# A change to a kernel

A Trainium2 kernel in Tile. Each change is traced through the code before it is run; then its result is given, and at the end why.

## The inputs

From the reference program:

~~~python
D_MODEL = 2048
BATCH = 1
SEQ = 512
DEPTH = 1
ML_HEADS = 8
ML_QK_DIM = D_MODEL // 2 // ML_HEADS
ML_V_DIM = D_MODEL // ML_HEADS
ML_QK_WIDTH = ML_HEADS * ML_QK_DIM
ML_WIDTH = ML_HEADS * ML_V_DIM
GATE_SOFTCAP = 15.0
DN_HEADS = 16
DN_HEAD_DIM = D_MODEL // DN_HEADS
DN_WIDTH = DN_HEADS * DN_HEAD_DIM
CONV_WIDTH = 4
CHUNK = 64
NORM_EPS = 1e-6
IN_SIZES = (ML_QK_WIDTH, ML_QK_WIDTH, ML_WIDTH, ML_WIDTH, ML_WIDTH, ML_HEADS, ML_HEADS,
            3 * DN_WIDTH, DN_WIDTH, DN_HEADS, DN_HEADS,
            D_MODEL, D_MODEL)
IN_DIM = sum(IN_SIZES)
OUT_DIM = ML_WIDTH + DN_WIDTH
kernel_name = "hybrid_mlstm_gdn_gated_merge"
_drawn_inputs = setup_inputs
def setup_inputs(seed: int = 0) -> dict:
    key = jax.random.key(seed)
    ks = jax.random.split(key, 13)
    x = jax.random.normal(ks[0], (BATCH, SEQ, D_MODEL), jnp.float32)
    norm_w = 1.0 + 0.05 * jax.random.normal(ks[1], (DEPTH, D_MODEL), jnp.float32)
    w_in = jax.random.normal(ks[2], (DEPTH, D_MODEL, IN_DIM), jnp.float32) * D_MODEL ** -0.5
    ml_i_bias = 0.1 * jax.random.normal(ks[3], (DEPTH, ML_HEADS), jnp.float32)
    ml_f_bias = 3.0 + 0.5 * jax.random.normal(ks[4], (DEPTH, ML_HEADS), jnp.float32)
    ml_norm_w = 1.0 + 0.05 * jax.random.normal(ks[5], (DEPTH, ML_WIDTH), jnp.float32)
    dn_conv_w = jax.random.normal(ks[6], (DEPTH, CONV_WIDTH, 3 * DN_WIDTH), jnp.float32) * CONV_WIDTH ** -0.5
    dn_a_log = jnp.log(jax.random.uniform(ks[7], (DEPTH, DN_HEADS), jnp.float32, 1.0, 16.0))
    dt = jnp.exp(jax.random.uniform(ks[8], (DEPTH, DN_HEADS), jnp.float32,
                                    math.log(1e-3), math.log(1e-1)))
    dn_dt_bias = dt + jnp.log(-jnp.expm1(-dt))
    dn_norm_w = 1.0 + 0.05 * jax.random.normal(ks[9], (DEPTH, DN_HEAD_DIM), jnp.float32)
    w_out = jax.random.normal(ks[10], (DEPTH, OUT_DIM, D_MODEL), jnp.float32) * OUT_DIM ** -0.5
    final_norm_w = 1.0 + 0.05 * jax.random.normal(ks[11], (D_MODEL,), jnp.float32)
    return {"x": x, "norm_w": norm_w, "w_in": w_in, "ml_i_bias": ml_i_bias,
            "ml_f_bias": ml_f_bias, "ml_norm_w": ml_norm_w, "dn_conv_w": dn_conv_w,
            "dn_a_log": dn_a_log, "dn_dt_bias": dn_dt_bias, "dn_norm_w": dn_norm_w,
            "w_out": w_out, "final_norm_w": final_norm_w}
def setup_inputs(seed=0):
    import zlib
    import numpy as np
    out = dict(_drawn_inputs(seed))
    spreads = {}
    factors = {'ml_i_bias': 64.0, 'ml_norm_w': 8.0, 'dn_norm_w': 4.613}
    for name, (base, spread) in spreads.items():
        noise = np.random.default_rng([zlib.crc32(name.encode()), seed]).standard_normal(out[name].shape)
        drawn = base * np.exp(spread * noise) if base else spread * noise
        out[name] = __import__('jax').numpy.asarray(drawn.astype(out[name].dtype))
    for name, factor in factors.items():
        out[name] = (out[name] * factor).astype(out[name].dtype)
    return out
~~~

## The kernel

This version passes the check below. Parts that the changes do not touch are left out, as marked.

~~~python
import math
from contextlib import ExitStack
import concourse.bass as bass
import concourse.tile as tile
from concourse import mybir
from concourse.masks import make_identity
from concourse._compat import with_exitstack
F32 = mybir.dt.float32
F32R = mybir.dt.float32r
AF = mybir.ActivationFunctionType
ALU = mybir.AluOpType
PSUM = mybir.MemoryType.PSUM if hasattr(mybir, "MemoryType") else bass.MemoryType.PSUM
DRAM = bass.MemoryType.DRAM
P = 128
S = 512
NC = S // P
D = 2048
KT = D // P
NB = 256
KP = 2
EPS = 1e-6
CAP = 15.0
MLH, DNH = 8, 16
ML_Q, ML_K, ML_V, ML_O, ML_Z = 0, 1024, 2048, 4096, 6144
ML_I = 8192
DN_Q, DN_K, DN_V, DN_Z = 8208, 10256, 12304, 14352
DN_B = 16400
GATE = 16432
BS = 32
NSYS = 32
UNITS = [("d", 0), ("d", 1), ("m", 0), ("d", 2), ("d", 3), ("m", 1),
         ("d", 4), ("d", 5), ("m", 2), ("d", 6), ("d", 7), ("m", 3)]
@with_exitstack
def hybrid_block(
    ctx: ExitStack,
    tc: tile.TileContext,
# ... lines 37 to 49 left out
):
    nc = tc.nc
    ctx.enter_context(tc.manual_schedule(engines={mybir.EngineType.PE}))
    V, A, G, T = nc.vector, nc.scalar, nc.gpsimd, nc.tensor
    cp = ctx.enter_context(tc.tile_pool(name="cp", bufs=1))
    wp = ctx.enter_context(tc.tile_pool(name="wp", bufs=4))
    dr = ctx.enter_context(tc.tile_pool(name="dr", bufs=1, space=DRAM))
    rows_d = dr.tile([32, S], F32, tag="rows", name="rows_d")
    h_d = dr.tile([2 * KT, P, S], F32, tag="hd", name="h_d")
    tg_d = dr.tile([NC, P, 2 * D], F32, tag="tgd", name="tg_d")
    ident = cp.tile([P, P], F32, tag="ident", name="ident")
    make_identity(nc, ident)
    ones2 = cp.tile([P, 2], F32, tag="ones2", name="ones2")
    G.memset(ones2, 1.0)
    convc = cp.tile([P, 192], F32, tag="convc", name="convc")
    normc = cp.tile([P, 33], F32, tag="normc", name="normc")
    bia = cp.tile([P, 48], F32, tag="bia", name="bia")
    def load_params(tp, psp):
        nr = tp.tile([33, P], F32, tag="prow", name="nrow")
# ... lines 69 to 73 left out
        for i in range(2):
            cr = tp.tile([96, P], F32, tag="crow", name=f"crow{i}", bufs=2)
# ... lines 76 to 81 left out
        pt = psp.tile([P, 512], F32, tag="wk", name="pprm")
# ... lines 83 to 86 left out
        V.tensor_scalar(out=normc[:, 16:32], in0=pt[:, 16:32], scalar1=0.25, scalar2=None, op0=ALU.mult)
        V.tensor_scalar(out=normc[:, 32:33], in0=pt[:, 32:33], scalar1=0.5, scalar2=None, op0=ALU.mult)
        V.tensor_scalar(out=convc, in0=pt[:, 64:256], scalar1=0.5, scalar2=None, op0=ALU.mult)
    def split_hi(hi, src):
        A.copy(hi, src)
    def split_lo(lo, src, hi):
        V.tensor_tensor(out=lo, in0=src, in1=hi.bitcast(F32), op=ALU.subtract)
    def load_w(ap, nk, ncol):
        with tc.high_priority(offset=4000):
            raw = wp.tile([P, nk, ncol], F32, tag="wr", name="wr")
            hi = wp.tile([P, nk, ncol], F32R, tag="wh", name="wh")
            lo = wp.tile([P, nk, ncol], F32R, tag="wl", name="wl")
            nc.sync.dma_start(raw, ap.rearrange("(k p) n -> p k n", p=P))
            split_hi(hi, raw)
            split_lo(lo, raw, hi)
        return hi, lo
    def win_piece(kt0, col0):
        return load_w(w_in[kt0 * P:(kt0 + KP) * P, col0:col0 + NB], KP, NB)
    clock = {"t": 0}
    active = []
    def start(gen, wait=0):
        active.append([gen, clock["t"] + wait])
    def tick():
        clock["t"] += 1
        for r in list(active):
            if r[1] <= clock["t"]:
                try:
                    r[1] = clock["t"] + (next(r[0]) or 2)
                except StopIteration:
                    active.remove(r)
    ups = ExitStack()
    up = ups.enter_context(tc.tile_pool(name="up", bufs=1, side="right"))
    uh = up.tile([P, KT, S], F32R, tag="uh", name="uh")
    ul = up.tile([P, KT, S], F32R, tag="ul", name="ul")
    pss = ctx.enter_context(ExitStack())
    psj = pss.enter_context(tc.tile_pool(name="psj", bufs=3, space=PSUM))
    psw = pss.enter_context(tc.tile_pool(name="psw", bufs=3, space=PSUM))
    pso = pss.enter_context(tc.tile_pool(name="pso", bufs=2, space=PSUM))
    def proj_cm(col0, before=None):
        ps = [psj.tile([P, S], F32, tag="pj", name="pj") for _ in range(2)]
        for kt0 in range(0, KT, KP):
            hi, lo = win_piece(kt0, col0)
            if before is not None:
                before(kt0)
            for j in range(2):
                for k in range(KP):
                    kt = kt0 + k
                    wsl = slice(j * P, (j + 1) * P)
                    T.matmul(ps[j], hi[:, k, wsl], uh[:, kt, :], start=(kt == 0), stop=False)
                    T.matmul(ps[j], hi[:, k, wsl], ul[:, kt, :], start=False, stop=False)
                    T.matmul(ps[j], lo[:, k, wsl], uh[:, kt, :], start=False, stop=(kt == KT - 1))
                tick()
        return ps
    def proj_tm(col0):
        ps = [psj.tile([P, 2, NB], F32, tag="pj", name="pjt") for _ in range(2)]
        for kt0 in range(0, KT, KP):
            hi, lo = win_piece(kt0, col0)
            for c in range(NC):
                for k in range(KP):
                    kt = kt0 + k
                    o = ps[c // 2][:, c % 2, :]
                    tsl = slice(c * P, (c + 1) * P)
                    T.matmul(o, uh[:, kt, tsl], hi[:, k, :], start=(kt == 0 and c % 2 == 0), stop=False,
                             skip_group_check=True)
                    T.matmul(o, uh[:, kt, tsl], lo[:, k, :], start=False, stop=False, skip_group_check=True)
                    T.matmul(o, ul[:, kt, tsl], hi[:, k, :], start=False, stop=(kt == KT - 1),
                             skip_group_check=True)
                if c % 2:
                    tick()
        return ps
    p0s = ExitStack()
    p0 = p0s.enter_context(tc.tile_pool(name="p0", bufs=1))
    xts = []
    for c in range(NC):
        xt = p0.tile([P, D], F32, tag=f"x{c}", name=f"xt{c}")
        nc.sync.dma_start(xt, x[c * P:(c + 1) * P, :])
        xts.append(xt)
    load_params(p0, psw)
    ss = p0.tile([P, NC], F32, tag="ss", name="ss")
    rs = p0.tile([P, NC], F32, tag="rs", name="rs")
    mhalf = cp.tile([P, NC], F32, tag="mhalf", name="mhalf")
    G.memset(mhalf, -0.5)
    half = cp.tile([P, 2, NC], F32, tag="half", name="half")
    G.memset(half, 0.5)
    for c in range(NC):
        jk = p0.tile([P, D], F32, tag="jk", name="jk")
        A.activation(jk, xts[c], AF.Square, accum_out=ss[:, c:c + 1])
        V.tensor_scalar(out=rs[:, c:c + 1], in0=ss[:, c:c + 1], scalar1=1.0 / D, scalar2=EPS,
                        op0=ALU.mult, op1=ALU.add)
        G.tensor_tensor(out=rs[:, c:c + 1], in0=rs[:, c:c + 1], in1=mhalf[:, c:c + 1], op=ALU.pow)
        V.tensor_scalar(out=xts[c], in0=xts[c], scalar1=rs[:, c:c + 1], scalar2=None, op0=ALU.mult)
    def make_u(kt):
        pool, tg = ((psw, "wk"), (pso, "o"))[kt % 2]
        pt = pool.tile([P, S], F32, tag=tg, name="put")
        for c in range(NC):
            T.transpose(pt[:, c * P:(c + 1) * P], xts[c][:, kt * P:(kt + 1) * P], ident)
        A.activation(uh[:, kt, :], pt, AF.Copy, scale=normc[:, kt:kt + 1])
        V.scalar_tensor_tensor(out=ul[:, kt, :], in0=pt, scalar=normc[:, kt:kt + 1],
                               in1=uh[:, kt, :].bitcast(F32), op0=ALU.mult, op1=ALU.subtract)
# ... lines 186 to 189 left out
    wk = wks.enter_context(tc.tile_pool(name="wkp", bufs=2))
    acol = cp.tile([P, NC, MLH], F32, tag="acol", name="acol")
    emcol = cp.tile([P, NC, MLH], F32, tag="emcol", name="emcol")
    ngam = cp.tile([P, NC, DNH], F32, tag="ngam", name="ngam")
    negeg = cp.tile([P, NC, DNH], F32, tag="negeg", name="negeg")
    beta = cp.tile([P, NC, DNH], F32, tag="beta", name="beta")
    def gates():
        wg = wk.tile([P, KT, 48], F32, tag="aq", name="wg", bufs=4)
        wgh = wk.tile([P, KT, 48], F32R, tag="aq", name="wgh", bufs=4)
        wgl = wk.tile([P, KT, 48], F32R, tag="aq", name="wgl", bufs=4)
# ... lines 200 to 204 left out
        pgt = psw.tile([P, NC, 48], F32, tag="wk", name="pgt")
# ... lines 206 to 211 left out
        sml = wk.tile([P, 10, NC, 24], F32, tag="big", name="sml", bufs=3)
        gt = wk.tile([P, NC, 48], F32, tag="big", name="gt", bufs=3)
# ... lines 214 to 216 left out
        V.tensor_scalar(out=beta, in0=tb, scalar1=0.5, scalar2=0.5, op0=ALU.mult, op1=ALU.add)
        cf = sml[:, 1, :, 0:16]
        V.tensor_tensor(out=cf, in0=gt[:, :, 0:16], in1=bia[:, 0:16].unsqueeze(1).to_broadcast([P, NC, 16]), op=ALU.add)
        A.activation(cf, cf, AF.Tanh, scale=1.0 / CAP)
        y, e, z, z2, sr, sp = (sml[:, i] for i in range(2, 8))
        V.tensor_scalar(out=y[:, :, 0:8], in0=cf[:, :, 8:16], scalar1=-CAP, scalar2=None, op0=ALU.mult)
        V.tensor_tensor(out=y[:, :, 8:24], in0=gt[:, :, 32:48], in1=bia[:, 32:48].unsqueeze(1).to_broadcast([P, NC, 16]), op=ALU.add)
        V.tensor_scalar(out=cf[:, :, 0:8], in0=cf[:, :, 0:8], scalar1=CAP, scalar2=None, op0=ALU.mult)
        V.scalar_tensor_tensor(out=e, in0=y, scalar=-1.0, in1=y, op0=ALU.mult, op1=ALU.max)
        A.activation(e, e, AF.Exp, scale=-1.0)
        V.tensor_scalar(out=z, in0=e, scalar1=2.0, scalar2=None, op0=ALU.add)
        V.reciprocal(z, z)
        V.tensor_tensor(out=z, in0=z, in1=e, op=ALU.mult)
        V.tensor_tensor(out=z2, in0=z, in1=z, op=ALU.mult)
        V.tensor_scalar(out=sr, in0=z2, scalar1=2.0 / 17.0, scalar2=2.0 / 15.0, op0=ALU.mult, op1=ALU.add)
# ... lines 232 to 234 left out
        V.tensor_tensor(out=sr, in0=sr, in1=z, op=ALU.mult)
        V.scalar_tensor_tensor(out=sp, in0=y, scalar=0.0, in1=sr, op0=ALU.max, op1=ALU.add)
        V.tensor_scalar(out=sp[:, :, 0:8], in0=sp[:, :, 0:8], scalar1=-1.0, scalar2=None, op0=ALU.mult)
        ea = sml[:, 8, 0, 0:16]
        A.activation(ea, bia[:, 16:32], AF.Exp)
        V.scalar_tensor_tensor(out=sp[:, :, 8:24], in0=sp[:, :, 8:24], scalar=-1.0,
                               in1=ea.unsqueeze(1).to_broadcast([P, NC, 16]), op0=ALU.mult, op1=ALU.mult)
        yield 10
        pri = psw.tile([P, S], F32, tag="wk", name="pri")
        prf = psw.tile([P, S], F32, tag="wk", name="prf")
        prg = pso.tile([P, S], F32, tag="o", name="prg")
# ... lines 246 to 250 left out
        def row(n, name, tag="g"):
            return wk.tile([n, S], F32, tag=tag, name=name, bufs=2 if tag in ("ke", "dm") else 4)
# ... lines 253 to 258 left out
        G.memset(msk.rearrange("p (c t) -> p c t", t=P)[:, :, 0:1], 0.0)
        br, mr, gam = row(MLH, "br"), row(MLH, "mr"), row(DNH, "gam", "dm")
        V.tensor_tensor_scan(out=gam, data0=msk, data1=gr, initial=0.0, op0=ALU.mult, op1=ALU.add)
        nc.scalar.dma_start(rows_d[16:32, :], gam)
        V.tensor_tensor_scan(out=br, data0=msk[0:MLH, :], data1=fr, initial=0.0, op0=ALU.mult, op1=ALU.add)
        V.tensor_tensor_scan(out=mr, data0=fr, data1=ir, initial=0.0, op0=ALU.add, op1=ALU.max)
        nr, iw, ar, er = row(MLH, "nr", "ke"), row(MLH, "iw", "vn"), row(MLH, "ar", "vn"), row(MLH, "er", "vn")
        V.tensor_tensor(out=nr, in0=br, in1=mr, op=ALU.subtract)
        V.tensor_tensor(out=ar, in0=ir, in1=br, op=ALU.subtract)
        A.activation(er, mr, AF.Exp, scale=-1.0)
        A.activation(iw[:, 0:P], nr[:, 0:P], AF.Exp)
        for c in range(1, NC):
            A.activation(iw[:, c * P:(c + 1) * P], nr[:, c * P:(c + 1) * P], AF.Exp, bias=mr[:, c * P - 1:c * P])
        nc.scalar.dma_start(rows_d[0:8, :], nr)
        nc.scalar.dma_start(rows_d[8:16, :], iw)
        yield 6
        pc = psw.tile([P, NC, 32], F32, tag="wk", name="pc")
        for c in range(NC):
            tsl = slice(c * P, (c + 1) * P)
            T.transpose(pc[:, c, 16:32], gam[:, tsl], ident[0:DNH, 0:DNH])
            T.transpose(pc[:, c, 0:8], ar[:, tsl], ident[0:MLH, 0:MLH])
            T.transpose(pc[:, c, 8:16], er[:, tsl], ident[0:MLH, 0:MLH])
        A.activation(negeg, pc[:, :, 16:32], AF.Exp)
        V.tensor_scalar(out=ngam, in0=pc[:, :, 16:32], scalar1=-1.0, scalar2=None, op0=ALU.mult)
        V.tensor_scalar(out=negeg, in0=negeg, scalar1=-1.0, scalar2=None, op0=ALU.mult)
        V.tensor_copy(acol, pc[:, :, 0:8])
        V.tensor_copy(emcol, pc[:, :, 8:16])
    NYP, NTB = 2, 2
    yps, tbs, tas = [], [], []
    for i in range(NYP):
        t = wk.tile([P, S + 3], F32, tag=f"yp{i}", name=f"yp{i}", bufs=1)
        G.memset(t[:, 0:3], 0.0)
        yps.append(t)
    for i in range(NTB):
        t = wk.tile([P, NC, P], F32, tag=f"tb{i}", name=f"tb{i}", bufs=1)
        G.memset(t, 0.0)
        tbs.append(t)
        t = wk.tile([64, NC, 64], F32, tag=f"ta{i}", name=f"ta{i}", bufs=1)
        G.memset(t, 0.0)
        tas.append(t)
    cnt = {"yp": 0, "tb": 0}
    def row_bcast(r, name):
        t = wk.tile([P, NC, P], F32, tag="rb", name=name, bufs=3)
        G.dma_start(t.rearrange("p c t -> p (c t)"), rows_d[r, :].partition_broadcast(P))
        return t
    def bc(col, n):
        return col.unsqueeze(2).to_broadcast([P, NC, n])
    def conv_silu(ps, ct, dst):
        yp = yps[cnt["yp"] % NYP]
        cnt["yp"] += 1
        A.copy(yp[:, 3:S + 3], ps)
        V.tensor_scalar(out=dst, in0=yp[:, 3:S + 3], scalar1=convc[:, 144 + ct:145 + ct], scalar2=None, op0=ALU.mult)
        for j in (2, 1, 0):
            V.scalar_tensor_tensor(out=dst, in0=yp[:, j:j + S], scalar=convc[:, 48 * j + ct:48 * j + ct + 1], in1=dst,
                                   op0=ALU.mult, op1=ALU.add)
        th = wk.tile([P, S], F32, tag="th", name="th")
        A.activation(th, dst, AF.Tanh)
        V.scalar_tensor_tensor(out=dst, in0=th, scalar=1.0, in1=dst, op0=ALU.add, op1=ALU.mult)
    def silu2(ps, dst):
        th = wk.tile([P, S], F32, tag="th", name="thz")
        A.activation(th, ps, AF.Tanh, scale=0.5)
        V.scalar_tensor_tensor(out=dst, in0=th, scalar=1.0, in1=ps, op0=ALU.add, op1=ALU.mult)
    def dn_front(hs, kq, u):
        sqs = []
        for j in range(2):
            sq = wk.tile([P, 2, S], F32, tag="big", name="sq", bufs=3)
            A.activation(sq, kq[j], AF.Square)
            sqs.append(sq)
        yield 5
        pn = psw.tile([P, 2, NC, 2, 2], F32, tag="wk", name="pn")
        for j in range(2):
            for c in range(NC):
                for w in range(2):
                    T.matmul(pn[:, j, c, w, :], sqs[j][:, w, c * P:(c + 1) * P], ones2, start=True, stop=True)
        nk = wk.tile([P, 2, NC], F32, tag="nk", name="nk")
        cs = wk.tile([P, 2, NC], F32, tag="cs", name="cs")
        qe = wk.tile([P, 2, NC], F32, tag="qe", name="qe")
        rk = wk.tile([P, 2, NC], F32, tag="rk", name="rk")
        V.tensor_scalar(out=nk, in0=pn[:, :, :, 0, 0], scalar1=EPS, scalar2=None, op0=ALU.add)
        V.tensor_scalar(out=qe, in0=pn[:, :, :, 1, 0], scalar1=EPS, scalar2=EPS * P, op0=ALU.add, op1=ALU.mult)
        V.reciprocal(rk, nk)
        for j in range(2):
            V.tensor_tensor(out=cs[:, j, :], in0=rk[:, j, :], in1=beta[:, :, hs[j]], op=ALU.mult)
        G.tensor_tensor(out=nk, in0=nk, in1=half, op=ALU.pow)
        u.update(nk=nk, qe=qe)
        yield 1
        ld = dr.tile([2 * NC, 4, BS, BS], F32, tag="ld", name="ld", bufs=2)
        for j in range(2):
            h = hs[j]
            aq = wk.tile([P, NC, 2, P], F32, tag="aq", name="aq", bufs=4)
            dm, eg, ge = u["dm"][j]
            kec = wk.tile([P, NC], F32, tag="kec", name="kec", bufs=4)
            for c in range(NC):
                tsl = slice(c * P, (c + 1) * P)
                if c % 2 == 0:
                    pk = psw.tile([P, 2, 2, P], F32, tag="wk", name="pk")
                T.matmul(pk[:, c % 2, :, :], kq[j][:, 0, tsl], kq[j][:, :, tsl], start=True, stop=True)
                V.scalar_tensor_tensor(out=aq[:, c, :, :], in0=pk[:, c % 2, :, :], scalar=cs[:, j, c:c + 1],
                                       in1=dm[:, c, :].unsqueeze(1).to_broadcast([P, 2, P]),
                                       op0=ALU.mult, op1=ALU.mult)
                if c % 2:
                    yield 1
            qt = kq[j][:, 1, :].rearrange("p (c t) -> p c t", t=P)
            G.tensor_tensor(out=qt, in0=qt, in1=eg, op=ALU.mult)
            V.tensor_tensor(out=kec, in0=cs[:, j, :], in1=dm[:, :, P - 1], op=ALU.mult)
            for b in range(4):
                bs = slice(b * BS, (b + 1) * BS)
                G.dma_start(ld[j * NC:(j + 1) * NC, b, :, :].rearrange("c s t -> s c t"), aq[bs, :, 0, bs])
            u["pre"].append((aq, ge, qt, kec))
        ls = wk.tile([NSYS, BS, BS], F32, tag="big", name="ls", bufs=3)
        G.dma_start(ls, ld.rearrange("g b s t -> (g b) s t"))
        xi = wk.tile([NSYS, BS, BS], F32, tag="big", name="xi", bufs=3)
        xif = xi.rearrange("p t m -> p (t m)")
        G.memset(xif, 0.0)
        G.memset(xif[:, 0:BS * BS:BS + 1], 1.0)
        for i in range(BS - 1):
            n, m = BS - 1 - i, i + 1
            tmp = wk.tile([NSYS, 256], F32, tag="tmp", name="tmp")
            tv = tmp[:, 0:n * m].rearrange("p (a b) -> p a b", b=m)
            V.tensor_tensor(out=tv, in0=ls[:, i, i + 1:BS].unsqueeze(2).to_broadcast([NSYS, n, m]),
                            in1=xi[:, i, 0:m].unsqueeze(1).to_broadcast([NSYS, n, m]), op=ALU.mult)
            V.tensor_tensor(out=xi[:, i + 1:BS, 0:m], in0=xi[:, i + 1:BS, 0:m], in1=tv, op=ALU.subtract)
        xt = wk.tile([NSYS, BS, BS], F32, tag="big", name="xt", bufs=3)
        G.tensor_copy(xt, xi.rearrange("p t m -> p m t"))
        xd = dr.tile([2, 2 * NC, P, BS], F32, tag="xd", name="xd", bufs=2)
        G.dma_start(xd[0].rearrange("g (b t) m -> (g b) t m", t=BS), xi)
        G.dma_start(xd[1].rearrange("g (b t) m -> (g b) t m", t=BS), xt)
        tn = wk.tile([P, 2 * NC, BS], F32, tag="tn", name="tn", bufs=1)
        tt = wk.tile([P, 2 * NC, BS], F32, tag="tt", name="tt", bufs=1)
        G.dma_start(tn, xd[0].rearrange("g p m -> p g m"))
        G.dma_start(tt, xd[1].rearrange("g p m -> p g m"))
        u.update(tn=tn, tt=tt)
    def dn_back(j, hs, kq, u):
        h = hs[j]
        aq, ge, qt, kec = u["pre"][j]
        nk, qe = u["nk"], u["qe"]
        pk = psw.tile([P, NC, P], F32, tag="wk", name="pkt")
        for c in range(NC):
            T.transpose(pk[:, c, :], kq[j][:, 0, c * P:(c + 1) * P], ident)
        ke = wk.tile([P, NC, P], F32, tag="ke", name="ke")
        V.tensor_tensor(out=ke, in0=pk, in1=bc(kec, P), op=ALU.mult)
        yield 1
        pv = psw.tile([P, NC, P], F32, tag="wk", name="pvt")
        for c in range(NC):
            T.transpose(pv[:, c, :], u["vt"][j][:, c * P:(c + 1) * P], ident)
        vn = wk.tile([P, NC, P], F32, tag="vn", name="vn", bufs=4)
        V.tensor_tensor(out=vn, in0=pv, in1=bc(nk[:, j, :], P), op=ALU.mult)
        yield 1
        tnj, ttj = u["tn"][:, j * NC:(j + 1) * NC, :], u["tt"][:, j * NC:(j + 1) * NC, :]
        tb = tbs[cnt["tb"] % NTB]
        ta = tas[cnt["tb"] % NTB]
        cnt["tb"] += 1
        for b in range(4):
            bs = slice(b * BS, (b + 1) * BS)
            G.tensor_copy(tb[bs, :, bs], ttj[bs])
        for b in range(2):
            bs = slice(b * BS, (b + 1) * BS)
            G.tensor_copy(ta[bs, :, bs], tnj[bs])
        p1 = psw.tile([P, NC, BS], F32, tag="wk", name="p1")
        for q in range(2):
            a0, a1 = slice(64 * q, 64 * q + 32), slice(64 * q + 32, 64 * q + 64)
            for c in range(NC):
                T.matmul(p1[a1, c, :], aq[a0, c, 0, a1], tnj[a0, c, :], start=True, stop=True)
        s1 = wk.tile([P, NC, BS], F32, tag="s1", name="s1")
# ... lines 423 to 426 left out
        p2 = psw.tile([P, 2, NC, BS], F32, tag="wk", name="p2")
# ... lines 428 to 437 left out
        p3 = psw.tile([P, NC, 64], F32, tag="wk", name="p3")
        for c in range(NC):
            T.matmul(p3[64:128, c, :], aq[0:64, c, 0, 64:128], ta[:, c, :], start=True, stop=True)
        s3 = wk.tile([P, NC, 64], F32, tag="s3", name="s3")
        A.mul(s3[64:128], p3[64:128], -1.0)
        yield 2
        p4 = psw.tile([P, NC, 64], F32, tag="wk", name="p4")
# ... lines 445 to 448 left out
        po = pso.tile([P, NC, P], F32, tag="o", name="po")
        ssq = wk.tile([P, NC], F32, tag="ssq", name="ssq")
        st = None
        for c in range(NC):
# ... lines 453 to 455 left out
            else:
                pr = psw.tile([P, P], F32, tag="wk", name="pr")
                T.matmul(pr, kq[j][:, 0, tsl], st, start=True, stop=True)
                r = wk.tile([P, P], F32, tag="r", name="r")
                V.scalar_tensor_tensor(out=r, in0=pr, scalar=negeg[:, c, h:h + 1], in1=vn[:, c, :],
                                       op0=ALU.mult, op1=ALU.add)
                T.matmul(po[:, c, :], qt[:, c, :], st, start=True, stop=False)
                yield 2
            pw = psw.tile([P, P], F32, tag="wk", name="pw")
            T.matmul(pw, tb[:, c, :], r, start=True, stop=True)
            w = wk.tile([P, P], F32, tag="w", name="w")
            A.copy(w, pw)
            yield 2
            if c < NC - 1:
                pst = psw.tile([P, P], F32, tag="wk", name="pst")
                T.matmul(pst, ke[:, c, :], w, start=True, stop=True)
                sn = wk.tile([P, P], F32, tag="st", name="st", bufs=4)
                if st is None:
                    V.tensor_copy(sn, pst)
                else:
                    V.scalar_tensor_tensor(out=sn, in0=st, scalar=ge[:, c:c + 1], in1=pst,
                                           op0=ALU.mult, op1=ALU.add)
            T.matmul(po[:, c, :], aq[:, c, 1, :], w, start=(st is None), stop=True)
            if c < NC - 1:
                st = sn
                yield 2
        jk = wk.tile([P, P], F32, tag="jk", name="jk")
        for c in range(NC):
            A.activation(jk, po[:, c, :], AF.Square, accum_out=ssq[:, c:c + 1])
        V.scalar_tensor_tensor(out=ssq, in0=ssq, scalar=1.0 / P, in1=qe[:, j, :], op0=ALU.mult, op1=ALU.add)
        rsd = wk.tile([P, NC], F32, tag="rsd", name="rsd")
        G.tensor_tensor(out=rsd, in0=ssq, in1=mhalf, op=ALU.pow)
        os_ = wk.tile([P, NC, P], F32, tag="os", name="os")
        V.tensor_tensor(out=os_, in0=po, in1=bc(rsd, P), op=ALU.mult)
        yield 5
        pt = psw.tile([P, S], F32, tag="wk", name="pot")
        for c in range(NC):
            T.transpose(pt[:, c * P:(c + 1) * P], os_[:, c, :], ident)
        ht = u["g"][j]
        V.scalar_tensor_tensor(out=ht, in0=pt, scalar=normc[:, 32:33], in1=ht, op0=ALU.mult, op1=ALU.mult)
        G.dma_start(h_d[KT + h], ht)
    def dn_unit(p):
        hs = (2 * p, 2 * p + 1)
        dcol = p * NB
        u = {"pre": [], "vt": [], "g": [], "dm": []}
        kq = [wk.tile([P, 2, S], F32, tag="kq", name=f"kq{h}", bufs=4) for h in hs]
        for which, base in ((0, DN_K), (1, DN_Q)):
            ps = proj_cm(base + dcol)
            for j in range(2):
                conv_silu(ps[j], (16 if which == 0 else 0) + hs[j], kq[j][:, which, :])
        for j in range(2):
            h = hs[j]
            rb = row_bcast(16 + h, "gb")
            dm = wk.tile([P, NC, P], F32, tag="dm", name="dm")
            G.affine_select(out=dm, in_=rb, pattern=[[0, NC], [1, P]], channel_multiplier=-1, base=0,
                            compare_op=ALU.is_ge, fill=-1e30)
            A.activation(rb, rb, AF.Exp)
            ge = wk.tile([P, NC], F32, tag="ge", name="ge", bufs=4)
            V.tensor_copy(ge, rb[:, :, P - 1])
            for c in range(NC):
                A.activation(dm[:, c, :], dm[:, c, :], AF.Exp, bias=ngam[:, c, h:h + 1])
            u["dm"].append((dm, rb, ge))
        start(dn_front(hs, kq, u))
        ps = proj_cm(DN_V + dcol)
        for j in range(2):
            vt = wk.tile([P, S], F32, tag="vn", name="vt", bufs=4)
            conv_silu(ps[j], 32 + hs[j], vt)
            u["vt"].append(vt)
        ps = proj_cm(DN_Z + dcol)
        for j in range(2):
            g = wk.tile([P, S], F32, tag="g", name="gz", bufs=4)
            silu2(ps[j], g)
            u["g"].append(g)
        start(dn_back(0, hs, kq, u), 2)
        start(dn_back(1, hs, kq, u), 3)
    def ml_rec(j, hs, kq, u):
        h = hs[j]
        v1 = u["v1"][j]
        kT, qT = kq[j][:, 0, :], kq[j][:, 1, :]
        em, iwb = u["em"][j]
        psc = psw.tile([P, NC, P], F32, tag="wk", name="psc")
        for c in range(NC):
            tsl = slice(c * P, (c + 1) * P)
            T.matmul(psc[:, c, :], kT[:, tsl], qT[:, tsl], start=True, stop=True)
        qi = qT.rearrange("p (c t) -> p c t", t=P)
        G.tensor_tensor(out=qi, in0=qi, in1=iwb, op=ALU.mult)
        w = wk.tile([P, NC, P], F32, tag="vn", name="wm", bufs=4)
        V.tensor_tensor(out=w, in0=psc, in1=em, op=ALU.mult)
        yield 1
        pk = psw.tile([P, NC, P], F32, tag="wk", name="mpk")
        for c in range(NC):
            T.transpose(pk[:, c, :], kT[:, c * P:(c + 1) * P], ident)
        kw = wk.tile([P, NC, P], F32, tag="ke", name="kw")
        V.tensor_tensor(out=kw, in0=pk, in1=em[:, :, P - 1:P].to_broadcast([P, NC, P]), op=ALU.mult)
        yield 2
        hm = [wk.tile([P, NC, P], F32, tag="os", name="hm") for _ in range(2)]
        c1 = None
        for c in range(NC):
            pn = pso.tile([P, NB + 1], F32, tag="o", name="pnum")
            T.matmul(pn, w[:, c, :], v1[:, c, :], start=True, stop=(c1 is None))
            if c1 is not None:
                T.matmul(pn, qi[:, c, :], c1, start=False, stop=True)
            yield 1
            if c < NC - 1:
                pcs = psw.tile([P, NB + 1], F32, tag="wk", name="pcs")
                T.matmul(pcs, kw[:, c, :], v1[:, c, :], start=True, stop=True)
                cn = wk.tile([P, NB + 1], F32, tag="c1", name="c1")
                if c1 is None:
                    V.tensor_copy(cn, pcs)
                else:
                    V.scalar_tensor_tensor(out=cn, in0=c1, scalar=iwb[:, c, P - 1:P], in1=pcs,
                                           op0=ALU.mult, op1=ALU.add)
                c1 = cn
            jk = wk.tile([P, NB], F32, tag="jk", name="mjk")
            sm = wk.tile([P, 4], F32, tag="sm", name="sm", bufs=4)
            A.activation(jk, pn[:, 0:NB], AF.Square, accum_out=sm[:, 0:1])
            V.tensor_copy(sm[:, 1:2], pn[:, NB:NB + 1])
            V.scalar_tensor_tensor(out=sm[:, 2:3], in0=sm[:, 1:2], scalar=-1.0, in1=sm[:, 1:2],
                                   op0=ALU.mult, op1=ALU.max)
            V.tensor_tensor(out=sm[:, 2:3], in0=sm[:, 2:3], in1=emcol[:, c, h:h + 1], op=ALU.max)
            V.scalar_tensor_tensor(out=sm[:, 2:3], in0=sm[:, 2:3], scalar=EPS, in1=sm[:, 2:3],
                                   op0=ALU.mult, op1=ALU.mult)
            V.scalar_tensor_tensor(out=sm[:, 2:3], in0=sm[:, 0:1], scalar=1.0 / NB, in1=sm[:, 2:3],
                                   op0=ALU.mult, op1=ALU.add)
            G.tensor_tensor(out=sm[:, 3:4], in0=sm[:, 2:3], in1=mhalf[:, 0:1], op=ALU.pow)
            for i in range(2):
                V.tensor_scalar(out=hm[i][:, c, :], in0=pn[:, i * P:(i + 1) * P], scalar1=sm[:, 3:4],
                                scalar2=None, op0=ALU.mult)
            yield 4
        u["hm"][j] = hm
    def ml_fin(j, hs, u):
        h = hs[j]
        hm = u["hm"][j]
        for i in range(2):
            pt = psw.tile([P, S], F32, tag="wk", name="mpt")
            for c in range(NC):
                T.transpose(pt[:, c * P:(c + 1) * P], hm[i][:, c, :], ident)
            kt = 2 * h + i
            ht = u["g"][j][i]
            V.scalar_tensor_tensor(out=ht, in0=pt, scalar=normc[:, 16 + kt:17 + kt], in1=ht,
                                   op0=ALU.mult, op1=ALU.mult)
            G.dma_start(h_d[kt], ht)
            yield 2
    def ml_both(hs, kq, u):
        for j in range(2):
            yield from ml_rec(j, hs, kq, u)
            yield from ml_fin(j, hs, u)
    def ml_unit(p):
        hs = (2 * p, 2 * p + 1)
        qcol, vcol = p * NB, 2 * p * NB
        u = {"v1": [], "em": [], "g": [], "hm": {}}
        kq = [wk.tile([P, 2, S], F32, tag="kq", name=f"mkq{h}", bufs=4) for h in hs]
        ps = proj_cm(ML_Q + qcol)
        for j in range(2):
            A.mul(kq[j][:, 1, :], ps[j], float(P) ** -0.5)
        ps = proj_cm(ML_K + qcol)
        for j in range(2):
            A.copy(kq[j][:, 0, :], ps[j])
        for j in range(2):
            g = [wk.tile([P, S], F32, tag="g", name="mg", bufs=4) for _ in range(2)]
            ps = proj_cm(ML_Z + vcol + j * NB)
            for i in range(2):
                silu2(ps[i], g[i])
            ps = proj_cm(ML_O + vcol + j * NB)
            for i in range(2):
                th = wk.tile([P, S], F32, tag="th", name="tho")
                A.activation(th, ps[i], AF.Tanh, scale=0.5)
                V.scalar_tensor_tensor(out=g[i], in0=th, scalar=1.0, in1=g[i], op0=ALU.add, op1=ALU.mult)
            u["g"].append(g)
        for j in range(2):
            ps = proj_tm(ML_V + vcol + j * NB)
            v1 = wk.tile([P, NC, NB + 1], F32, tag="aq", name="v1", bufs=4)
            G.memset(v1[:, :, NB:NB + 1], 1.0)
            for i in range(2):
                A.copy(v1[:, 2 * i:2 * i + 2, 0:NB], ps[i])
            u["v1"].append(v1)
            h = hs[j]
            rb = row_bcast(h, "nrb")
            iwb = row_bcast(8 + h, "iwb")
            em = wk.tile([P, NC, P], F32, tag="dm", name="em")
            G.affine_select(out=em, in_=rb, pattern=[[0, NC], [1, P]], channel_multiplier=-1, base=0,
                            compare_op=ALU.is_ge, fill=-1e30)
            for c in range(NC):
                A.activation(em[:, c, :], em[:, c, :], AF.Exp, bias=acol[:, c, h:h + 1])
            u["em"].append((em, iwb))
        start(ml_both(hs, kq, u), 5)
    start(gates())
    for kind, p in UNITS:
        (dn_unit if kind == "d" else ml_unit)(p)
    hh, hl = {}, {}
    def load_h(pool, base):
        hh[base] = pool.tile([P, KT, S], F32R, tag="hh", name=f"hh{base}")
        hl[base] = pool.tile([P, KT, S], F32R, tag="hl", name=f"hl{base}")
        for k in range(KT):
            raw = wp.tile([P, S], F32, tag="wr", name="hr")
            nc.sync.dma_start(raw, h_d[base + k])
            split_hi(hh[base][:, k, :], raw)
            split_lo(hl[base][:, k, :], raw, hh[base][:, k, :])
            yield 2
    h1s = ctx.enter_context(ExitStack())
    closed = False
    for b in range(2 * D // NB):
        ps = proj_tm(GATE + b * NB)
        for i in range(2):
            tg = wp.tile([P, 2, NB], F32, tag="tg", name="tgs", bufs=3)
            A.activation(tg, ps[i], AF.Tanh, scale=0.5)
            G.dma_start(tg_d[2 * i:2 * i + 2, :, b * NB:(b + 1) * NB].rearrange("c p n -> p c n"), tg)
        if not active and not closed:
            closed = True
            wks.close()
            h1p = h1s.enter_context(tc.tile_pool(name="h1p", bufs=1))
            start(load_h(h1p, 0))
            bp = h1s.enter_context(tc.tile_pool(name="bp", bufs=1))
            hf = bp.tile([P, NC, D], F32, tag="hf", name="hf")
# ... lines 670 to 674 left out
    h2p = h1s.enter_context(tc.tile_pool(name="h2p", bufs=1, side="right"))
    ssf = bp.tile([P, NC, 4], F32, tag="ssf", name="ssf")
    NO = 512
    banks = (((psj, "pj"),) * 3 + ((psw, "wk"),), ((psw, "wk"),) * 2 + ((pso, "o"),) * 2)
    start(load_h(h2p, KT))
    for nb in range(D // NO):
        nsl = slice(nb * NO, (nb + 1) * NO)
        for br in range(2):
            base = br * KT
            ps = [pool.tile([P, NO], F32, tag=t, name="py") for pool, t in banks[br]]
# ... lines 685 to 693 left out
            for c in range(NC):
                tg = wp.tile([P, NO], F32, tag="tg", name="tgl", bufs=3)
# ... lines 696 to 699 left out
                if br == 1:
                    jk = wp.tile([P, NO], F32, tag="tg", name="fjk", bufs=3)
                    A.activation(jk, hf[:, c, nsl], AF.Square, accum_out=ssf[:, c, nb:nb + 1])
    fw = []
    for nb in range(D // NO):
        f = wp.tile([P, NO], F32, tag=("wr", "wh", "wl", "wr")[nb], name=f"fw{nb}")
        nc.sync.dma_start(f, final_norm_w[nb * NO:(nb + 1) * NO].partition_broadcast(P))
        fw.append(f)
    rf = bp.tile([P, NC], F32, tag="rf", name="rf")
    for c in range(NC):
        V.reduce_sum(out=rf[:, c:c + 1], in_=ssf[:, c, :], axis=mybir.AxisListType.X)
        V.tensor_scalar(out=rf[:, c:c + 1], in0=rf[:, c:c + 1], scalar1=1.0 / D, scalar2=EPS,
                        op0=ALU.mult, op1=ALU.add)
        G.tensor_tensor(out=rf[:, c:c + 1], in0=rf[:, c:c + 1], in1=mhalf[:, 0:1], op=ALU.pow)
# ... lines 714 to 718 left out
_INS = ["x", "norm_w", "w_in", "ml_i_bias", "ml_f_bias", "ml_norm_w", "dn_conv_w",
        "dn_a_log", "dn_dt_bias", "dn_norm_w", "w_out", "final_norm_w"]
def kernel(**inputs):
# ... lines 722 to 726 left out
    for name in _INS:
# ... lines 728 to 731 left out
        args.append(nc.dram_tensor(f"in_{name}_dram", a.shape, mybir.dt.from_np(a.dtype), kind="ExternalInput").ap())
    out = nc.dram_tensor("out_0_dram", (S, D), F32, kind="ExternalOutput").ap()
# ... lines 734 to 738 left out
~~~

## The check

Each version is built for the chip and then run in the instruction-level simulator with its race detector on. The run must end, and the outputs must be finite and agree with the reference within bounds. A version can fail by a data race, a semaphore race, a deadlock, NaN or inf, wrong values, a read of memory that it has not written, or a refusal by the build. The simulator fills memory that was never written with NaN and refuses most reads of bytes that still belong to an earlier tile. Tile gives a tile its slot at its first write; tiles of one tag take their slots in the order in which the code first writes them, while other ready work may be reordered; a deadlock over slots is found when the kernel is built.

## Change 1, to the kernel above

~~~diff
--- before.py
+++ after.py
@@ -169,7 +169,7 @@
     half = cp.tile([P, 2, NC], F32, tag="half", name="half")
     G.memset(half, 0.5)
     for c in range(NC):
-        jk = p0.tile([P, D], F32, tag="jk", name="jk")
+        jk = p0.tile([P, D], F32, tag="jk", name="jk", bufs=1)
         A.activation(jk, xts[c], AF.Square, accum_out=ss[:, c:c + 1])
         V.tensor_scalar(out=rs[:, c:c + 1], in0=ss[:, c:c + 1], scalar1=1.0 / D, scalar2=EPS,
                         op0=ALU.mult, op1=ALU.add)
@@ -283,7 +283,7 @@
         V.tensor_scalar(out=negeg, in0=negeg, scalar1=-1.0, scalar2=None, op0=ALU.mult)
         V.tensor_copy(acol, pc[:, :, 0:8])
         V.tensor_copy(emcol, pc[:, :, 8:16])
-    NYP, NTB = 2, 2
+    NYP, NTB = 3, 2
     yps, tbs, tas = [], [], []
     for i in range(NYP):
         t = wk.tile([P, S + 3], F32, tag=f"yp{i}", name=f"yp{i}", bufs=1)
@@ -311,66 +311,63 @@
         for j in (2, 1, 0):
             V.scalar_tensor_tensor(out=dst, in0=yp[:, j:j + S], scalar=convc[:, 48 * j + ct:48 * j + ct + 1], in1=dst,
                                    op0=ALU.mult, op1=ALU.add)
-        th = wk.tile([P, S], F32, tag="th", name="th")
+        th = wk.tile([P, S], F32, tag="th", name="th", bufs=3)
         A.activation(th, dst, AF.Tanh)
         V.scalar_tensor_tensor(out=dst, in0=th, scalar=1.0, in1=dst, op0=ALU.add, op1=ALU.mult)
     def silu2(ps, dst):
-        th = wk.tile([P, S], F32, tag="th", name="thz")
+        th = wk.tile([P, S], F32, tag="th", name="thz", bufs=3)
+        A.copy(dst, ps)
         A.activation(th, ps, AF.Tanh, scale=0.5)
-        V.scalar_tensor_tensor(out=dst, in0=th, scalar=1.0, in1=ps, op0=ALU.add, op1=ALU.mult)
-    def dn_front(hs, kq, u):
+        V.scalar_tensor_tensor(out=dst, in0=th, scalar=1.0, in1=dst, op0=ALU.add, op1=ALU.mult)
+    def token_norms(kq, which, u, key):
         sqs = []
         for j in range(2):
-            sq = wk.tile([P, 2, S], F32, tag="big", name="sq", bufs=3)
-            A.activation(sq, kq[j], AF.Square)
+            sq = wk.tile([P, S], F32, tag="th", name="sq", bufs=3)
+            A.activation(sq, kq[j][:, which, :], AF.Square)
             sqs.append(sq)
         yield 5
-        pn = psw.tile([P, 2, NC, 2, 2], F32, tag="wk", name="pn")
-        for j in range(2):
-            for c in range(NC):
-                for w in range(2):
-                    T.matmul(pn[:, j, c, w, :], sqs[j][:, w, c * P:(c + 1) * P], ones2, start=True, stop=True)
+        pn = psw.tile([P, 2, NC, 2], F32, tag="wk", name="pn")
+        for j in range(2):
+            for c in range(NC):
+                T.matmul(pn[:, j, c, :], sqs[j][:, c * P:(c + 1) * P], ones2, start=True, stop=True)
+        u[key] = pn[:, :, :, 0]
+    def dn_front_k(hs, kq, u):
+        yield from token_norms(kq, 0, u, "k2")
         nk = wk.tile([P, 2, NC], F32, tag="nk", name="nk")
         cs = wk.tile([P, 2, NC], F32, tag="cs", name="cs")
-        qe = wk.tile([P, 2, NC], F32, tag="qe", name="qe")
-        rk = wk.tile([P, 2, NC], F32, tag="rk", name="rk")
-        V.tensor_scalar(out=nk, in0=pn[:, :, :, 0, 0], scalar1=EPS, scalar2=None, op0=ALU.add)
-        V.tensor_scalar(out=qe, in0=pn[:, :, :, 1, 0], scalar1=EPS, scalar2=EPS * P, op0=ALU.add, op1=ALU.mult)
-        V.reciprocal(rk, nk)
-        for j in range(2):
-            V.tensor_tensor(out=cs[:, j, :], in0=rk[:, j, :], in1=beta[:, :, hs[j]], op=ALU.mult)
+        V.tensor_scalar(out=nk, in0=u["k2"], scalar1=EPS, scalar2=None, op0=ALU.add)
+        V.reciprocal(cs, nk)
+        for j in range(2):
+            V.tensor_tensor(out=cs[:, j, :], in0=cs[:, j, :], in1=beta[:, :, hs[j]], op=ALU.mult)
+        u["nk"] = nk
+        for j in range(2):
+            dm, eg, ge = u["dm"][j]
+            G.tensor_tensor(out=dm, in0=dm, in1=bc(cs[:, j, :], P), op=ALU.mult)
+            kec = wk.tile([P, NC], F32, tag="kec", name="kec", bufs=4)
+            G.tensor_copy(kec, dm[:, :, P - 1])
+            u["kec"].append(kec)
         G.tensor_tensor(out=nk, in0=nk, in1=half, op=ALU.pow)
-        u.update(nk=nk, qe=qe)
-        yield 1
+        yield 3
         ld = dr.tile([2 * NC, 4, BS, BS], F32, tag="ld", name="ld", bufs=2)
         for j in range(2):
-            h = hs[j]
             aq = wk.tile([P, NC, 2, P], F32, tag="aq", name="aq", bufs=4)
-            dm, eg, ge = u["dm"][j]
-            kec = wk.tile([P, NC], F32, tag="kec", name="kec", bufs=4)
+            u["aq"].append(aq)
+            pk = psw.tile([P, NC, P], F32, tag="wk", name="pk")
             for c in range(NC):
                 tsl = slice(c * P, (c + 1) * P)
-                if c % 2 == 0:
-                    pk = psw.tile([P, 2, 2, P], F32, tag="wk", name="pk")
-                T.matmul(pk[:, c % 2, :, :], kq[j][:, 0, tsl], kq[j][:, :, tsl], start=True, stop=True)
-                V.scalar_tensor_tensor(out=aq[:, c, :, :], in0=pk[:, c % 2, :, :], scalar=cs[:, j, c:c + 1],
-                                       in1=dm[:, c, :].unsqueeze(1).to_broadcast([P, 2, P]),
-                                       op0=ALU.mult, op1=ALU.mult)
-                if c % 2:
-                    yield 1
-            qt = kq[j][:, 1, :].rearrange("p (c t) -> p c t", t=P)
-            G.tensor_tensor(out=qt, in0=qt, in1=eg, op=ALU.mult)
-            V.tensor_tensor(out=kec, in0=cs[:, j, :], in1=dm[:, :, P - 1], op=ALU.mult)
+                T.matmul(pk[:, c, :], kq[j][:, 0, tsl], kq[j][:, 0, tsl], start=True, stop=True)
+            V.tensor_tensor(out=aq[:, :, 0, :], in0=pk, in1=u["dm"][j][0], op=ALU.mult)
             for b in range(4):
                 bs = slice(b * BS, (b + 1) * BS)
                 G.dma_start(ld[j * NC:(j + 1) * NC, b, :, :].rearrange("c s t -> s c t"), aq[bs, :, 0, bs])
-            u["pre"].append((aq, ge, qt, kec))
+            yield 1
         ls = wk.tile([NSYS, BS, BS], F32, tag="big", name="ls", bufs=3)
         G.dma_start(ls, ld.rearrange("g b s t -> (g b) s t"))
         xi = wk.tile([NSYS, BS, BS], F32, tag="big", name="xi", bufs=3)
         xif = xi.rearrange("p t m -> p (t m)")
         G.memset(xif, 0.0)
         G.memset(xif[:, 0:BS * BS:BS + 1], 1.0)
+        yield 4
         for i in range(BS - 1):
             n, m = BS - 1 - i, i + 1
             tmp = wk.tile([NSYS, 256], F32, tag="tmp", name="tmp")
@@ -378,6 +375,8 @@
             V.tensor_tensor(out=tv, in0=ls[:, i, i + 1:BS].unsqueeze(2).to_broadcast([NSYS, n, m]),
                             in1=xi[:, i, 0:m].unsqueeze(1).to_broadcast([NSYS, n, m]), op=ALU.mult)
             V.tensor_tensor(out=xi[:, i + 1:BS, 0:m], in0=xi[:, i + 1:BS, 0:m], in1=tv, op=ALU.subtract)
+            if i % 2:
+                yield 1
         xt = wk.tile([NSYS, BS, BS], F32, tag="big", name="xt", bufs=3)
         G.tensor_copy(xt, xi.rearrange("p t m -> p m t"))
         xd = dr.tile([2, 2 * NC, P, BS], F32, tag="xd", name="xd", bufs=2)
@@ -388,9 +387,25 @@
         G.dma_start(tn, xd[0].rearrange("g p m -> p g m"))
         G.dma_start(tt, xd[1].rearrange("g p m -> p g m"))
         u.update(tn=tn, tt=tt)
+    def dn_front_q(hs, kq, u):
+        yield from token_norms(kq, 1, u, "q2")
+        qe = wk.tile([P, 2, NC], F32, tag="qe", name="qe")
+        V.tensor_scalar(out=qe, in0=u["q2"], scalar1=EPS, scalar2=EPS * P, op0=ALU.add, op1=ALU.mult)
+        u["qe"] = qe
+        for j in range(2):
+            pk = psw.tile([P, NC, P], F32, tag="wk", name="pqk")
+            for c in range(NC):
+                tsl = slice(c * P, (c + 1) * P)
+                T.matmul(pk[:, c, :], kq[j][:, 0, tsl], kq[j][:, 1, tsl], start=True, stop=True)
+            dm, eg, ge = u["dm"][j]
+            V.tensor_tensor(out=u["aq"][j][:, :, 1, :], in0=pk, in1=dm, op=ALU.mult)
+            qt = kq[j][:, 1, :].rearrange("p (c t) -> p c t", t=P)
+            G.tensor_tensor(out=qt, in0=qt, in1=eg, op=ALU.mult)
+            u["qt"].append(qt)
+            yield 1
     def dn_back(j, hs, kq, u):
         h = hs[j]
-        aq, ge, qt, kec = u["pre"][j]
+        aq, qt, kec, ge = u["aq"][j], u["qt"][j], u["kec"][j], u["dm"][j][2]
         nk, qe = u["nk"], u["qe"]
         pk = psw.tile([P, NC, P], F32, tag="wk", name="pkt")
         for c in range(NC):
@@ -479,7 +494,7 @@
             if c < NC - 1:
                 st = sn
                 yield 2
-        jk = wk.tile([P, P], F32, tag="jk", name="jk")
+        jk = wk.tile([P, P], F32, tag="jk", name="jk", bufs=1)
         for c in range(NC):
             A.activation(jk, po[:, c, :], AF.Square, accum_out=ssq[:, c:c + 1])
         V.scalar_tensor_tensor(out=ssq, in0=ssq, scalar=1.0 / P, in1=qe[:, j, :], op0=ALU.mult, op1=ALU.add)
@@ -497,12 +512,11 @@
     def dn_unit(p):
         hs = (2 * p, 2 * p + 1)
         dcol = p * NB
-        u = {"pre": [], "vt": [], "g": [], "dm": []}
+        u = {"aq": [], "qt": [], "kec": [], "vt": [], "g": [], "dm": []}
         kq = [wk.tile([P, 2, S], F32, tag="kq", name=f"kq{h}", bufs=4) for h in hs]
-        for which, base in ((0, DN_K), (1, DN_Q)):
-            ps = proj_cm(base + dcol)
-            for j in range(2):
-                conv_silu(ps[j], (16 if which == 0 else 0) + hs[j], kq[j][:, which, :])
+        ps = proj_cm(DN_K + dcol)
+        for j in range(2):
+            conv_silu(ps[j], 16 + hs[j], kq[j][:, 0, :])
         for j in range(2):
             h = hs[j]
             rb = row_bcast(16 + h, "gb")
@@ -515,7 +529,11 @@
             for c in range(NC):
                 A.activation(dm[:, c, :], dm[:, c, :], AF.Exp, bias=ngam[:, c, h:h + 1])
             u["dm"].append((dm, rb, ge))
-        start(dn_front(hs, kq, u))
+        start(dn_front_k(hs, kq, u))
+        ps = proj_cm(DN_Q + dcol)
+        for j in range(2):
+            conv_silu(ps[j], hs[j], kq[j][:, 1, :])
+        start(dn_front_q(hs, kq, u))
         ps = proj_cm(DN_V + dcol)
         for j in range(2):
             vt = wk.tile([P, S], F32, tag="vn", name="vt", bufs=4)
@@ -526,8 +544,8 @@
             g = wk.tile([P, S], F32, tag="g", name="gz", bufs=4)
             silu2(ps[j], g)
             u["g"].append(g)
-        start(dn_back(0, hs, kq, u), 2)
-        start(dn_back(1, hs, kq, u), 3)
+        start(dn_back(0, hs, kq, u), 4)
+        start(dn_back(1, hs, kq, u), 5)
     def ml_rec(j, hs, kq, u):
         h = hs[j]
         v1 = u["v1"][j]
@@ -566,7 +584,7 @@
                     V.scalar_tensor_tensor(out=cn, in0=c1, scalar=iwb[:, c, P - 1:P], in1=pcs,
                                            op0=ALU.mult, op1=ALU.add)
                 c1 = cn
-            jk = wk.tile([P, NB], F32, tag="jk", name="mjk")
+            jk = wk.tile([P, NB], F32, tag="jk", name="mjk", bufs=1)
             sm = wk.tile([P, 4], F32, tag="sm", name="sm", bufs=4)
             A.activation(jk, pn[:, 0:NB], AF.Square, accum_out=sm[:, 0:1])
             V.tensor_copy(sm[:, 1:2], pn[:, NB:NB + 1])
@@ -581,7 +599,7 @@
             for i in range(2):
                 V.tensor_scalar(out=hm[i][:, c, :], in0=pn[:, i * P:(i + 1) * P], scalar1=sm[:, 3:4],
                                 scalar2=None, op0=ALU.mult)
-            yield 4
+            yield 4 if c < NC - 1 else 7
         u["hm"][j] = hm
     def ml_fin(j, hs, u):
         h = hs[j]
@@ -618,7 +636,7 @@
                 silu2(ps[i], g[i])
             ps = proj_cm(ML_O + vcol + j * NB)
             for i in range(2):
-                th = wk.tile([P, S], F32, tag="th", name="tho")
+                th = wk.tile([P, S], F32, tag="th", name="tho", bufs=3)
                 A.activation(th, ps[i], AF.Tanh, scale=0.5)
                 V.scalar_tensor_tensor(out=g[i], in0=th, scalar=1.0, in1=g[i], op0=ALU.add, op1=ALU.mult)
             u["g"].append(g)
~~~

### Trace

1. The diff in order.
- `p0` `jk` gains `bufs=1`; its pool already has `bufs=1`.
- `NYP` goes from 2 to 3: one more `[P, S + 3]` tile, tag `yp2`.
- Tag `th` goes to `bufs=3` at all of its uses, and `silu2` copies `ps` to `dst` first.
- `dn_front` splits into `token_norms`, `dn_front_k` and `dn_front_q`; `sq` moves from tag `big` to `th`; `rk` goes; `cs` is folded into `dm` on G.
- Yields are added in the substitution loop; `dn_back` takes its operands from `u["aq"]`, `u["qt"]`, `u["kec"]`, `u["dm"]`.
- Tag `jk` in `wk` goes to `bufs=1`; `dn_back` waits become 4 and 5; `ml_rec` yields 7 at its last chunk.
- `dn_unit`: the K projection alone now precedes the `dm` block and `start(dn_front_k)`; the Q projection follows, then `start(dn_front_q)`.

2. Space. `yp2` adds 2060 bytes and `th` adds 2048; `jk` frees 1024 and `rk` two small slots. Growth is about 3 KiB per partition. The total cannot be formed exactly because tiles of other pools and left-out lines contribute. No fault is shown here.

3. `silu2`. `A.copy(dst, ps)` writes `dst` before the V instruction reads it as `in1`. `ps` is PSUM and is read by ScalarE only, which is legal. The in-place V operation has both inputs in SBUF at partition 0. This closes.

4. `token_norms`. Does holding two `sq` tiles of tag `th` across `yield 5` starve the slots? The generator begins one tick after `start`, and its matmuls are issued 5 ticks later, inside the 16 ticks of the next projection. No `th` tile of the main path is written in between, since `conv_silu` comes after the projection ends. Three slots against two held leaves no cycle. Each `pn` matmul is a single group with `start=True, stop=True`; clearing the bits of the bank does no harm, because nothing accumulates there.

5. Names in `u` at trace time. `dn_front_k`, started at tick s, runs at s+1, then s+6, s+9, s+10, s+11, s+15, then 15 loop yields (odd i from 1 to 29), ending near s+30. `u["aq"]` is full by s+10. `dn_front_q` starts at s+16, first runs at s+17, and reads `u["aq"]` at s+22. `dn_back` starts at s+48 plus 4, after `tn`, `tt` and `qt` exist. These orders hold.

6. GpSimd operands. `G.tensor_tensor(out=dm, in0=dm, in1=bc(cs[:, j, :], P))`, the `kec` copy and the `pow` all touch SBUF only. The PSUM views `u["k2"]` and `u["q2"]` are read by V. The Trainium skill's page on PSUM says GpSimd has no access to PSUM, and no G line here asks for it. The products also match algebraically: `aq` = `pk` times `dm` times `cs` in both halves, and `kec` is the last column of the scaled `dm`.

7. The `dm` block has moved ahead of a projection. Who writes what it reads, and when? It reads `rows_d[16 + h]` through `row_bcast`, and `ngam[:, c, h:h + 1]` as the bias in `A.activation(dm[:, c, :], dm[:, c, :], AF.Exp, bias=ngam[:, c, h:h + 1])`. Both are written in `gates()`, a generator started just before the unit loop by `start(gates())`.

8. Running the clock by hand. Let t0 be the clock at `start(gates())`; `active` holds `[gen, t0]`.
- Tick t0+1 at the earliest: first segment, up to `yield 10`, so due at t0+11 at the earliest. It writes `beta`.
- Tick t0+11 at the earliest: second segment, with the scans and `nc.scalar.dma_start(rows_d[16:32, :], gam)`, up to `yield 6`, so due at t0+17 at the earliest.
- Tick t0+17 at the earliest: third segment, with the transposes into `pc`, then `negeg`, `ngam`, `acol`, `emcol`.

Some lines of `gates` are left out. Any yield in them could only delay the third segment, so t0+17 is the earliest.

9. Ticks in unit 0. `UNITS[0]` is `("d", 0)`. `proj_cm` loops `kt0` over 0, 2, ..., 14, that is 8 trips, and calls `tick()` once per `j`, 2 per trip: 16 ticks. Before the change, K and Q gave 32 ticks, and the third segment, at t0+17 at the earliest, fell inside the Q projection, ahead of the `dm` block. After the change only K precedes it, so the clock stands at t0+16 when the `dm` block is emitted.

10. First trip of that block, j=0, h=0. `row_bcast(16, "gb")` reads `rows_d` row 16, written earlier by the second segment of `gates()`: good. `affine_select` fills `dm`. Then c=0 reads `ngam[:, 0, 0:1]`. The only printed write is `V.tensor_scalar(out=ngam, in0=pc[:, :, 16:32], ...)`, emitted at least one tick later, in the Q projection. Could another write cover it? `ngam` is made by `cp.tile` with no memset printed, and its pool has one slot that belongs to nothing else. Could scheduling move the write earlier? Tile derives dependencies from emission order, so the later write waits behind the read instead of feeding it.

11. The same read repeats for c=0..3 and h=0,1 in unit 0. Unit 1 and later emit the block well after t0+17 and are sound. Other consumers in unit 0 are in order: `beta` comes from t0+1 at the earliest, and `negeg` is read by the unit in `dn_back`. The ML units read `acol` and `emcol` far later.

12. Remaining hunks. `jk` with one slot merely serialises users on ScalarE. `yield 4 if c < NC - 1 else 7` only moves later work. The left-out parts of `dn_back` cannot alter step 10.

13. Weighing. The read of `ngam` before its first write follows from fixed trace-time counts and holds on every schedule. It is met as a read of memory that nothing has written, before any NaN from it could reach `dm`, `aq` or an output. The forecast is a failure by an unwritten read.

Verdict before the run: it reads memory that it has not written, or goes out of bounds (chance of passing: 4 in 100).

### Result

The version read memory that it had not written, or went out of bounds.

~~~text
RuntimeError: Attempt to read data for sbuf tensor ngam_267 (id: 30) accessed memory that's uninitialized
~~~

## Trying a fix

Steps 8 to 10 found this fault: the message's `ngam` is the bias read by the `dm` block, emitted at t0+16 before its write at t0+17 or later. Emitting that block inside `dn_front_k`, after `token_norms`, puts it at t0+22 and keeps the split.

~~~diff
--- before.py
+++ after.py
@@ -342,4 +342,16 @@
         u["nk"] = nk
         for j in range(2):
+            h = hs[j]
+            rb = row_bcast(16 + h, "gb")
+            dm = wk.tile([P, NC, P], F32, tag="dm", name="dm")
+            G.affine_select(out=dm, in_=rb, pattern=[[0, NC], [1, P]], channel_multiplier=-1, base=0,
+                            compare_op=ALU.is_ge, fill=-1e30)
+            A.activation(rb, rb, AF.Exp)
+            ge = wk.tile([P, NC], F32, tag="ge", name="ge", bufs=4)
+            V.tensor_copy(ge, rb[:, :, P - 1])
+            for c in range(NC):
+                A.activation(dm[:, c, :], dm[:, c, :], AF.Exp, bias=ngam[:, c, h:h + 1])
+            u["dm"].append((dm, rb, ge))
+        for j in range(2):
             dm, eg, ge = u["dm"][j]
             G.tensor_tensor(out=dm, in0=dm, in1=bc(cs[:, j, :], P), op=ALU.mult)
@@ -518,16 +530,4 @@
         for j in range(2):
             conv_silu(ps[j], 16 + hs[j], kq[j][:, 0, :])
-        for j in range(2):
-            h = hs[j]
-            rb = row_bcast(16 + h, "gb")
-            dm = wk.tile([P, NC, P], F32, tag="dm", name="dm")
-            G.affine_select(out=dm, in_=rb, pattern=[[0, NC], [1, P]], channel_multiplier=-1, base=0,
-                            compare_op=ALU.is_ge, fill=-1e30)
-            A.activation(rb, rb, AF.Exp)
-            ge = wk.tile([P, NC], F32, tag="ge", name="ge", bufs=4)
-            V.tensor_copy(ge, rb[:, :, P - 1])
-            for c in range(NC):
-                A.activation(dm[:, c, :], dm[:, c, :], AF.Exp, bias=ngam[:, c, h:h + 1])
-            u["dm"].append((dm, rb, ge))
         start(dn_front_k(hs, kq, u))
         ps = proj_cm(DN_Q + dcol)
~~~

The `ngam` read now follows its write by five ticks if the left-out lines of `gates` add no yield. `dn_front_q` first needs `u["dm"]` at s+22, and the list is full at s+6. No tile or byte is added, and the order within tags `rb`, `dm` and `ge` stays. After an ML unit the second `dm` still waits for `em`, with two `psw` slots left to turn over. A fault hidden behind the first read is the main risk. Chance of passing: 83 in 100.

The patched version passed the check.

The run confirms that emitting the `dm` block after `token_norms` lets the `ngam` read find written data; it does not separate the five-tick margin from a smaller one, and the patched version was not run on a chip. The patch cures the fault. It gives up the block's earlier place, six ticks sooner. The margin assumes no further yield in the left-out lines of `gates`, as the forecast says. No other place needs mending.

## Why change 1 failed

Tile takes dependencies from the order in which the code emits accesses: a read emitted ahead of the only write of its tile is ordered before that write, never fed by it.

In the original kernel the Q projection also preceded the block. That gave 32 ticks, and the write fell among them.

A chip would be harmed: the bias of head 0 and head 1 in unit 0 would be whatever bytes lay there.

The trace in hindsight. Steps 8 to 10 decided it: recounted, t0+16 holds, and t0+17 is only the earliest tick for the write.

Step 8 stated openly that left-out lines of `gates` could only delay the third segment. Step 11's "`beta` comes from t0+1 at the earliest" shows the order only if no yield in the unseen lines before it delays it past its read. The result settles the doubt in step 10 about an unseen earlier write of `ngam`: none took effect. The patched version keeps the rest of the split, so the accesses cleared in steps 3, 4 and 6 passed there in the simulator.

To carry over. When a change moves a block to an earlier place in a kernel whose helper generators are emitted on a tick counter, count the ticks up to the block in the first unit and compare them with the tick that emits the write of each tile it reads.
